# A change to a kernel

A Trainium2 kernel in raw Bass. Each change is traced through the code before it is run; then its result is given, and at the end why.

## The inputs

From the reference program:

~~~python
D_MODEL = 1024
BATCH = 1
SEQ = 256
DEPTH = 1
POOL_WINDOWS = (2, 4, 8, 16)
POOL_GROUPS = len(POOL_WINDOWS)
POOL_GROUP_DIM = D_MODEL // 8
POOL_WIDTH = POOL_GROUPS * POOL_GROUP_DIM
DN_HEAD_DIM = 128
DN_HEADS = D_MODEL // 128
DN_WIDTH = DN_HEADS * DN_HEAD_DIM
CONV_WIDTH = 4
CHUNK = 64
FFN_HIDDEN = ((8 * D_MODEL // 3) + 127) // 128 * 128
N_SUBLAYERS = 3
RMS_EPS = 1e-6
L2_EPS = 1e-6
MIX_IN_SIZES = (POOL_WIDTH, DN_WIDTH, DN_WIDTH, DN_WIDTH, DN_WIDTH, DN_HEADS, DN_HEADS, D_MODEL, D_MODEL)
MIX_IN_WIDTH = int(sum(MIX_IN_SIZES))
MIX_IN_SPLITS = tuple(int(s) for s in np.cumsum(MIX_IN_SIZES)[:-1])
DEPTH_2 = 2
N_ATTN_HEADS = 8
ATTN_HEAD_DIM = 64
ATTN_WIDTH = N_ATTN_HEADS * ATTN_HEAD_DIM
MOBA_BLOCK = 256
MOBA_TOPK = 3
Q_CHUNK = 16
CONV_WIDTH_2 = 512
CONV_K = 3
N_BRANCH = 2
SPLIT_SIZES = (ATTN_WIDTH, ATTN_WIDTH, ATTN_WIDTH, CONV_WIDTH_2, CONV_WIDTH_2, CONV_WIDTH_2, D_MODEL, D_MODEL)
IN_COLS = sum(SPLIT_SIZES)
PEER_HEADS = 8
def setup_inputs(seed=0):
    out = dict(first_inputs(seed))
    for name, value in second_inputs(seed + 1).items():
        if name != "x":
            out[name + "_2"] = value
    return out
def setup_inputs(seed=0):
    import zlib
    import numpy as np
    out = dict(_drawn_inputs(seed))
    spreads = {}
    factors = {'ada_b': 2.9, 'dn_norm_g': 3.818, 'norm2_g_2': 2.827, 'final_g_2': 2.902}
    for name, (base, spread) in spreads.items():
        noise = np.random.default_rng([zlib.crc32(name.encode()), seed]).standard_normal(out[name].shape)
        drawn = base * np.exp(spread * noise) if base else spread * noise
        out[name] = __import__('jax').numpy.asarray(drawn.astype(out[name].dtype))
    for name, factor in factors.items():
        out[name] = (out[name] * factor).astype(out[name].dtype)
    return out
~~~

## The kernel

This version passes the check below. Parts that the changes do not touch are left out, as marked.

~~~python
from contextlib import ExitStack
import numpy as np
import concourse.bass as bass
from concourse import mybir
ALU = mybir.AluOpType
ACT = mybir.ActivationFunctionType
F32 = mybir.dt.float32
F32R = mybir.dt.float32r
BF16 = mybir.dt.bfloat16
U32 = mybir.dt.uint32
AX = mybir.AxisListType.X
P = 128
T = 256
TT = T // P
D = 1024
DT = D // P
FFN = 2816
FT = FFN // P
POOL_WINDOWS = (2, 4, 8, 16)
NPOOL = len(POOL_WINDOWS)
PADP = 16
# ... lines 22 to 26 left out
LAYERS = 2
NKEYS = 128
TOPK = 16
PAIRS = HEADS * TOPK
HALF = NKEYS // 2
GROUP = 8
TURNS = T // GROUP
# ... lines 34 to 40 stand in the diff
N_CAND = 64
CAND_ROWS = ((0, 1, 16, 0), (1, 3, 8, 16), (4, 4, 4, 40), (8, 8, 1, 56))
N_ADA1, N_ADA2 = 72, 48
U_FFN1 = 0
N_FFN = 3 * FT
U_MIX = U_FFN1 + N_FFN
N_MIX = 52
U_POOLP = U_MIX + N_MIX
U_MIXO = U_POOLP + 4
U_FFN2 = U_MIXO + 16
U_L2 = U_FFN2 + N_FFN
O_QK, O_V, O_REST, O_OUT, O_WQ, O_SK, O_PEER = 0, 8, 12, 40, 56, 72, 74
N_L2 = O_PEER + 2 * NKEYS
# ... lines 54 to 106 left out
def build(nc, weights, ada_weights, crows, params, const1, const2, smallw, out):
    with ExitStack() as ctx:
        def sb(name, shape, dt=F32):
            return ctx.enter_context(nc.sbuf_tensor(name, shape, dt))
        sems = {}
        def sem(name):
            if name not in sems:
                sems[name] = ctx.enter_context(nc.semaphore(name))
# ... lines 115 to 121 stand in the diff
        act_hi = sb("act_hi", [P, 2, T], F32R)
        act_lo = sb("act_lo", [P, 2, T], F32R)
        arena = sb("arena", [P, ARENA])
        extra = sb("extra", [P, EXTRA])
        par = sb("par", [P, N_PAR])
        k1 = sb("k1", [P, N_K1])
        mod = sb("mod", [P, N_ADA1 + LAYERS * N_ADA2])
        nscale = sb("nscale", [P, 7 * 8])
# ... lines 130 to 134 left out
        acc = ctx.enter_context(nc.psum_tensor("acc", [P, 4, 512], F32))
        st = ctx.enter_context(nc.psum_tensor("st", [P, 4, 512], F32))
        acc_t = acc[:, :, :].rearrange("p b (u t) -> p (b u) t", u=2)
# ... lines 138 to 169 left out
        nh = ar(23816, DT, T)
# ... lines 171 to 231 left out
        c_part = [[a[:, 0, :], a[:, 1, :], h[:, 4, :], h[:, 5, :]] for a, h in ((act_hi, h_hi), (act_lo, h_lo))]
# ... lines 233 to 271 left out
        landed = [sem(f"landed{s}") for s in range(RING)]
        hi_ready = sem("w_hi_ready")
        taken = sem("w_taken")
# ... lines 275 to 278 left out
        used = sem("weights_used")
# ... lines 280 to 282 left out
        def nth(u):
            return u - U_FFN1 + 1
# ... lines 285 to 288 left out
        def plus(i, per, n):
            return n if i is None else i * per + n
# ... lines 291 to 312 left out
        def shift1(s):
            return mod[:, 24 * s:24 * s + 8]
# ... lines 315 to 318 left out
        def mod2(l, k):
            at = N_ADA1 + N_ADA2 * l + 8 * k
            return mod[:, at:at + 8]
        block = ctx.enter_context(nc.Block())
        @block.sync
        def _(sp):
# ... lines 325 to 327 left out
            def first_unit(k):
                sp.dma_start(ring[:, k, :], weights[k]).then_inc(landed[k], 16)
            sp.dma_start(c_row, crows[0]).then_inc(sem("c_in"), 16)
            first_ada(0, 6)
            sp.dma_start(x_t[:, :, :].rearrange("p a t -> p (a t)"), params[:, N_PAR:N_PAR + DT * T])\
              .then_inc(sem("x_in"), 16)
            first_ada(6, 11)
            first_unit(0)
# ... lines 336 to 343 stand in the diff
                    sp.dma_start(ring[:, s, :],
                                 weights[bass.ds(i * RING + s, 1), :, :].rearrange("a p n -> p (a n)"))\
                      .then_inc(landed[s], 16)
            for n in range(DT // 2):
                rows = nh[:, 2 * n:2 * n + 2, :].rearrange("p a t -> p (a t)")
                sp.wait_ge(sem("normed"), 2 * n + 2)
                sp.dma_start(out[:, 2 * n * T:2 * n * T + 2 * T], rows).then_inc(sem("out"), 16)
            sp.wait_ge(sem("out"), 16 * (DT // 2))
        @block.scalar
# ... lines 353 to 375 stand in the diff
            def split(name, before, src, n):
                for half in range(2):
                    t = slice(half * n // 2, (half + 1) * n // 2)
                    eng.wait_ge(sem(name + "_full"), before + half + 1)
# ... lines 380 to 395 stand in the diff
                        .then_inc(sem("norm_hi"), 1)
            eng.wait_ge(sem("zrow"), 1)
# ... lines 398 to 404 left out
            hi(U_FFN1)
            hi(U_FFN1 + 1)
            eng.wait_ge(sem("par_in"), 16)
            stage(eng, ST["ada"])
            def ffn(f):
                if f == 0:
                    eng.dma_start(k1[:, N_K1 - TT * T:N_K1], const1[:, N_K1 - TT * T:N_K1]).then_inc(sem("dist_in"), 16)
# ... lines 412 to 418 stand in the diff
                    eng.wait_ge(sem("act"), plus(i, 4, FT * f + j + 1))
                    nc_a.activation(act_hi[:, j % 2, :], act[:, j % 2, :], ACT.Copy).then_inc(sem("act_hi"), 1)
                def body(j, i=None, per=0):
                    silu((j + 1) % 2)
                    step(base + 3 + 3 * j, i, per)
# ... lines 424 to 427 left out
                    if j < FT - 2:
                        step(base + 5 + 3 * j, i, per)
# ... lines 430 to 432 left out
                upper(0)
                step(base + 2)
# ... lines 435 to 443 stand in the diff
                if p < 2:
                    dst = xp[:, 2 * p:2 * p + 2, PADP:PADP + T]
                else:
                    dst = qkv_raw[:, 2 * (p - 2):2 * (p - 1), 3:3 + T]
                    for t in (2 * p - 4, 2 * p - 3):
                        nc_a.activation(qkv[:, t, :], src[:, t % 2, :], ACT.Copy,
                                        scale=pc("conv_w", 24 * (CONV - 1) + t, 1))
                nc_a.activation(dst, src, ACT.Copy).then_inc(sem("proj_out"), 1)
# ... lines 452 to 516 left out
            for lv in range(1, LEVELS):
                for g in range(4):
                    eng.wait_ge(sem("lv_x"), 4 * lv + g + 1)
                    nc_a.activation(x_s[:, 4 * g:4 * g + 4, :], st[:, g, :].rearrange("p (a b) -> p a b", b=128),
                                    ACT.Copy).then_inc(sem("lv_xs"), 1)
# ... lines 522 to 524 left out
            def out_of(dst, src, name):
                nc_a.activation(dst, src.rearrange("p (a b) -> p a b", b=128), ACT.Copy).then_inc(sem(name), 1)
# ... lines 527 to 536 left out
            for m in range(4):
                eng.wait_ge(sem("o_psum"), m + 1)
                nc_a.activation(o_t[:, 2 * m:2 * m + 2, :], st[:, m, :].rearrange("p (u t) -> p u t", u=2),
                                ACT.Copy).then_inc(sem("o_t"), 1)
# ... lines 541 to 545 left out
            def o_upper(half):
                t = slice(4 * half, 4 * half + 4)
                eng.wait_ge(sem("o_full"), half + 1)
                nc_a.activation(h_hi[:, t, :], o_t[:, t, :], ACT.Copy).then_inc(sem("o_hi"), 1)
# ... lines 550 to 552 left out
            for k in range(15):
                if k == 14:
                    root_table()
                step(U_MIXO + k)
                if k in MIX_SPLIT:
                    t = MIX_SPLIT[k]
# ... lines 559 to 574 stand in the diff
                        dst = qk2[:, 2 * p:2 * p + 2, :]
                    elif p < 6:
                        dst = vt[:, 2 * p - 8:2 * p - 6, :]
                    elif p < 12:
                        dst = bch[:, 2 * p - 12:2 * p - 10, :]
                    else:
                        dst = (gc2, ga2)[(p - 12) // 4][:, 2 * ((p - 12) % 4):2 * ((p - 12) % 4) + 2, :]
                    nc_a.activation(dst, src, ACT.Copy).then_inc(sem("proj2"), 1)
# ... lines 583 to 589 left out
                for p in range(N_EARLY // 2):
                    steps(U + O_QK + 2 * p, 2)
                    evict(p)
                    if p == N_EARLY // 2 - 2:
                        eng.wait_ge(sem("v_tok"), l + 1)
                        nc_a.activation(v2, acc[:, 0:2, :], ACT.Copy).then_inc(sem("v2"), 1)
                        exps(0)
                def c_upper(half):
                    dst = act_hi[:, :, :] if half == 0 else h_hi[:, 4:6, :]
                    nc_a.activation(dst, yc[:, 2 * half:2 * half + 2, :], ACT.Copy).then_inc(sem("yc_hi"), 1)
                for h in range(AH):
# ... lines 601 to 607 left out
                    nc_a.activation(pt_b[h % 2], acc[:, h % 2, 0:384], ACT.Copy).then_inc(sem("pt"), 1)
# ... lines 609 to 612 left out
                    if h == AH - 1:
                        eng.wait_ge(used, nth(U + O_OUT - 1))
                        c_upper(1)
                    evict(N_EARLY // 2 + h)
                for m in range(2):
                    eng.wait_ge(sem("pv"), 8 * l + 4 * m + 4)
                    nc_a.activation(h_hi[:, 2 * m:2 * m + 2, :], acc[:, 2 + m, :].rearrange("p (u t) -> p u t", u=2),
                                    ACT.Copy).then_inc(sem("y_hi"), 1)
                for k in range(15):
# ... lines 622 to 626 left out
                        nc_a.activation(ga2, ga2, ACT.Sigmoid).then_inc(sem("gates2"), 1)
                    if k in MRG_SPLIT:
                        m = MRG_SPLIT[k]
# ... lines 630 to 638 stand in the diff
                                    ACT.Copy).then_inc(sem("qq"), 1)
                if l == 0:
                    eng.wait_ge(ada_taken, 8 * Q_LATE)
# ... lines 642 to 653 left out
                def gelu_of(n, i=None):
                    dst = experts[:, n, :] if i is None else \
                        experts[:, bass.ds(i * 4 + n, 1), :].rearrange("p a t -> p (a t)")
                    nc_a.activation(dst, st[:, u_bank(n), 0:T], ACT.Gelu_apprx_tanh).then_inc(sem("gelu"), 1)
# ... lines 658 to 676 left out
                nc_a.activation(gate_t, st[:, 3, 0:T], ACT.Copy).then_inc(sem("selt"), 1)
                def upper(n, i=None):
                    src = experts[:, n, :] if i is None else \
                        experts[:, bass.ds(i * 4 + n, 1), :].rearrange("p a t -> p (a t)")
                    nc_a.activation(act_hi[:, n % 2, :], src, ACT.Copy).then_inc(sem("gated_hi"), 1)
# ... lines 682 to 686 left out
                def v_half(first):
                    v_base = base + NKEYS
                    for n in range(first, first + HALF - 4):
                        eng.wait_ge(used, nth(v_base + n))
                        upper(n + 2)
                        step(v_base + n)
                    for n in range(first + HALF - 4, first + HALF):
                        if n + 2 < NKEYS:
                            eng.wait_ge(used, nth(v_base + n))
# ... lines 696 to 701 left out
                v_half(HALF)
                root_table()
# ... lines 704 to 724 stand in the diff
                    lo(u + 2, i, per)
                else:
                    eng.wait_ge(used, nth(u))
# ... lines 728 to 730 left out
            def split(name, before, src, n, at=0):
                for half in range(2):
                    t = slice(half * n // 2, (half + 1) * n // 2)
                    eng.wait_ge(sem(name + "_hi"), before + half + 1)
                    v.tensor_tensor(h_lo[:, t, :], src[:, t, :], h_hi[:, t, :], ALU.subtract)\
                        .then_inc(sem(name + "_lo"), 1)
# ... lines 737 to 743 stand in the diff
                def lower(t):
                    eng.wait_ge(sem("norm_hi"), DT * m + t + 1)
                    v.scalar_tensor_tensor(out=h_lo[:, t, :], in0=nh[:, t, :], scalar=b[:, t:t + 1],
                                           in1=h_hi[:, t, :], op0=ALU.add, op1=ALU.subtract)\
                        .then_inc(sem("norm_lo"), 1)
                for t in range(DT):
                    ins = v.scalar_tensor_tensor(out=dst[:, t, :], in0=x_t[:, t, :], scalar=a[:, t:t + 1], in1=rstd_of(n),
                                                 op0=ALU.mult, op1=ALU.mult)
                    ins.then_inc(sem("nh" if b is not None else "normed" if n == 8 else "x_tile"), 1)
                    if b is not None and t >= 2:
                        lower(t - 2)
# ... lines 755 to 762 stand in the diff
                    eng.wait_ge(ada_first_in[n], 16 if n >= N_FIRST - 2 else 32)
                    w = ada_first[:, n, :]
                elif late is not None:
                    m = late + n - 8 * (Q_LATE if late else Q_MIX)
                    w = ada_late[:, m % 2, :]
                    eng.wait_ge(ada_late_in[m % 2], plus(i, 16 * (per // 2), 16 * (m // 2 + 1)))
                else:
                    m = n - N_FIRST - (N_LATE if n >= 8 * Q_C2 else 0)
                    w = ada_ring[:, m % ADA_RING, :]
                    eng.wait_ge(ada_landed[m % ADA_RING], plus(i, 16 * (per // ADA_RING), 16 * (m // ADA_RING + 1)))
# ... lines 773 to 805 left out
            def add_to_x(gate, n, u):
                for t in range(DT):
                    if t < 6:
                        eng.wait_ge(sem("acc_bank"), 3 * n + t // 2 + 1)
                    else:
                        eng.wait_ge(used, nth(u))
                    ins = v.scalar_tensor_tensor(out=x_t[:, t, :], in0=acc_t[:, t, :], scalar=gate[:, t:t + 1],
                                                 in1=x_t[:, t, :], op0=ALU.mult, op1=ALU.add)
# ... lines 814 to 820 stand in the diff
                    v.tensor_tensor(act[:, b, :], gate_s[:, b, :], st[:, 2 + b, 0:T], ALU.mult).then_inc(sem("act"), 1)
                def lower(j, i=None):
                    eng.wait_ge(sem("act_hi"), plus(i, 4, FT * f + j + 1))
                    b = j % 2
                    v.tensor_tensor(act_lo[:, b, :], act[:, b, :], act_hi[:, b, :], ALU.subtract)\
# ... lines 826 to 855 left out
                u = base + N_FFN - 4
# ... lines 857 to 859 left out
                eng.wait_ge(used, nth(u + 1))
                mult(FT - 1)
                step(u + 1)
# ... lines 863 to 872 stand in the diff
                eng.wait_ge(sem("proj_out"), m + 3)
                for j in range(CONV - 1):
                    for t in (2 * m, 2 * m + 1):
                        w = pc("conv_w", 24 * j + t, 1)
                        ins = v.scalar_tensor_tensor(out=qkv[:, t, :], in0=qkv_raw[:, t, j:j + T], scalar=w,
                                                     in1=qkv[:, t, :], op0=ALU.mult, op1=ALU.add)
# ... lines 879 to 922 left out
            v.tensor_tensor(k_sc, g_end, g_col[:, 0, :], ALU.subtract).then_inc(sem("k_arg"), 1)
# ... lines 924 to 952 left out
            for g in range(NPOOL):
                eng.wait_ge(sem("ya0_hi"), 2 * (g // 2) + 2)
                v.scalar_tensor_tensor(out=h_lo[:, 4 + g, :], in0=acc[:, 2 + g // 2, (g % 2) * T:(g % 2) * T + T],
                                       scalar=pc("pool_scale", g, 1), in1=h_hi[:, 4 + g, :], op0=ALU.mult,
                                       op1=ALU.subtract).then_inc(sem("ya0_lo"), 1)
            ident4 = ident.unsqueeze(1).to_broadcast([P, 4, P])
            for g in range(4):
# ... lines 960 to 962 left out
                v.tensor_tensor(d_t[:, sl, :], ident4, off_t[0][:, sl, :], ALU.subtract).then_inc(sem("lv_d"), 1)
            for lv in range(1, LEVELS):
                for g in range(4):
# ... lines 966 to 971 left out
                    v.tensor_tensor(d_t[:, sl, :], d_t[:, sl, :],
                                    acc[:, b + 1, :].rearrange("p (a b) -> p a b", b=128),
                                    ALU.subtract).then_inc(sem("lv_d"), 1)
# ... lines 975 to 984 left out
            def pool_fill(k):
                step(U_POOLP + k)
                eng.wait_ge(used, nth(U_POOLP + k))
# ... lines 988 to 1008 left out
            def o_lower(half):
                t = slice(4 * half, 4 * half + 4)
                eng.wait_ge(sem("o_hi"), half + 1)
                v.tensor_tensor(h_lo[:, t, :], o_t[:, t, :], h_hi[:, t, :], ALU.subtract).then_inc(sem("o_lo"), 1)
# ... lines 1013 to 1018 left out
            for k in range(15):
                if k < 14:
                    step(U_MIXO + k)
                if k in DN_AT:
                    t = DN_AT.index(k)
                    eng.wait_ge(used, nth(U_MIXO + k))
                    v.tensor_tensor(g_dn[:, t, :], st[:, t % 4, 0:T], g_dn[:, t, :], ALU.mult).then_inc(sem("dn_gated"), 1)
                    eng.wait_ge(sem("dn_gated"), t + 1)
                    v.tensor_tensor(merged[:, t, :], merged[:, t, :], g_dn[:, t, :], ALU.add)\
                        .then_inc(sem("merged_full"), 1)
                if k in MIX_SPLIT:
                    t = MIX_SPLIT[k]
                    eng.wait_ge(sem("merged_hi"), t + 1)
                    v.tensor_tensor(mix_part[1][t], merged[:, t, :], mix_part[0][t], ALU.subtract)\
# ... lines 1033 to 1038 stand in the diff
            norm(3, pc("final_g"), None, x_t)
            scale2_of(0, 0)
# ... lines 1041 to 1047 stand in the diff
                    eng.wait_ge(sem("s_psum"), AH * l + h + 1)
                    link(v.scalar_tensor_tensor(out=s_b[b], in0=dist.rearrange("p (q s) -> p q s", q=2),
                                                scalar=-(2.0 ** (-8.0 * (h + 1) / AH)) * AHD ** 0.5,
                                                in1=st[:, b, :].rearrange("p (q s) -> p q s", q=2),
                                                op0=ALU.mult, op1=ALU.add))
# ... lines 1053 to 1083 left out
                def c_lower(half):
                    dst, hi_t = (act_lo[:, :, :], act_hi[:, :, :]) if half == 0 else (h_lo[:, 4:6, :], h_hi[:, 4:6, :])
                    eng.wait_ge(sem("yc_hi"), 2 * l + half + 1)
                    v.tensor_tensor(dst, yc[:, 2 * half:2 * half + 2, :], hi_t, ALU.subtract).then_inc(sem("yc_lo"), 1)
# ... lines 1088 to 1103 left out
                for m in range(2):
                    eng.wait_ge(sem("y_hi"), 2 * l + m + 1)
                    v.tensor_tensor(h_lo[:, 2 * m:2 * m + 2, :], acc[:, 2 + m, :].rearrange("p (u t) -> p u t", u=2),
                                    h_hi[:, 2 * m:2 * m + 2, :], ALU.subtract).then_inc(sem("y_lo"), 1)
                def gated(n, at, gates, t):
                    eng.wait_ge(used, nth(U + O_OUT + at))
# ... lines 1110 to 1112 left out
                for k in range(15):
# ... lines 1114 to 1122 left out
                    if k in AP_AT:
# ... lines 1124 to 1128 left out
                        v.tensor_tensor(ga2[:, sl, :], ga2[:, sl, :], gc2[:, sl, :], ALU.add).then_inc(sem("mrg2_full"), 1)
                    if k in MRG_SPLIT:
                        m = MRG_SPLIT[k]
                        eng.wait_ge(sem("mrg2_hi"), 4 * l + m + 1)
                        v.tensor_tensor(mrg_pair[1][m], ga2[:, 2 * m:2 * m + 2, :], mrg_pair[0][m], ALU.subtract)\
# ... lines 1134 to 1141 stand in the diff
                        dot(8 * Q_WQ + k)
                steps(U + O_SK, 2)
                eng.wait_ge(sem("scores"), 8 * l + 8)
# ... lines 1145 to 1180 left out
                v.tensor_tensor(ge_.rearrange("p (g k) -> p g k", k=TOPK), best,
                                best[:, :, 0:1].to_broadcast([P, 16, TOPK]), ALU.subtract).then_inc(sem("best_c"), 1)
# ... lines 1183 to 1235 left out
                def right(half, g, i=None):
                    n = 2 * TURNS * l + TURNS * half + g
                    b = g % 2
                    if n >= 2:
                        eng.wait_ge(sem("g_psum"), plus(i, 2, n - 1))
# ... lines 1241 to 1244 left out
                def weigh(half, g, i=None):
                    n = 2 * TURNS * l + TURNS * half + g
                    b = g % 2
                    eng.wait_ge(sem("hot_eq"), plus(i, 2, n + 1))
# ... lines 1249 to 1255 left out
                def multiply(half, g, i=None):
                    n = 2 * TURNS * l + TURNS * half + g
                    eng.wait_ge(sem("g_psum"), plus(i, 2, n + 1))
# ... lines 1259 to 1261 left out
                def lower(n, i=None):
                    eng.wait_ge(sem("gated_hi"), plus(i, 4, NKEYS * l + n + 1))
                    src = experts[:, n, :] if i is None else                         experts[:, bass.ds(i * 4 + n, 1), :].rearrange("p a t -> p (a t)")
                    v.tensor_tensor(act_lo[:, n % 2, :], src, act_hi[:, n % 2, :], ALU.subtract)                        .then_inc(sem("gated_lo"), 1)
# ... lines 1266 to 1335 left out
                for half in range(2):
                    if half == 0:
                        eng.wait_ge(sem("y_bank"), 3 * l + 2)
                    else:
                        eng.wait_ge(used, nth(v_base + NKEYS - 1))
# ... lines 1341 to 1345 left out
                for t in range(DT):
                    eng.wait_ge(sem("y_back"), DT * l + (t | 1) + 1)
                    v.scalar_tensor_tensor(out=x_t[:, t, :], in0=y_channels[t], scalar=mod2(l, 5)[:, t:t + 1],
# ... lines 1349 to 1354 stand in the diff
        def _(eng):
            link = linker(eng, "pool_chain")
# ... lines 1357 to 1369 left out
            def late_load(n, m, i=None):
                if m % N_LATE > 1:
                    eng.wait_ge(ada_taken, plus(i, 2, n - 1))
# ... lines 1373 to 1379 left out
            eng.wait_ge(sem("norm_lo"), 2 * DT)
# ... lines 1381 to 1387 left out
            for k in range(NPOOL):
                dst = (pool_a, pool_b)[k % 2]
# ... lines 1390 to 1398 left out
            g.tensor_tensor(pooled, pooled, xp[:, :, PADP:PADP + T], ALU.subtract).then_inc(sem("pooled"), 1)
# ... lines 1400 to 1456 left out
        def _(eng):
            mm = nc.tensor.matmul
# ... lines 1459 to 1465 stand in the diff
                eng.wait_ge(taken, plus(i, per, u + 1))
                for t in range(DT):
                    ins = mm(dst(t), w_lo[:, u % 2, t * P:(t + 1) * P], hi_t(t), start=False,
                             stop=last and (t == DT - 1 or not shared), skip_group_check=True)
                ins.then_inc(used, 1)
            def finish(u, lhs_t, rhs_t, first=False):
                eng.wait_ge(hi_ready, nth(u))
# ... lines 1473 to 1499 stand in the diff
                             stop=t == DT - 1, skip_group_check=True)
                ins.then_inc(used, 1)
            def rows_of(m):
                return lambda t, part_: (sem("norm_" + part_), DT * m + t + 1)
            def squares(n):
                for t in range(DT):
                    eng.wait_ge(sem("sq"), DT * n + t + 1)
                    for half in range(TT):
                        ins = mm(sums_of(n)[:, half * P:(half + 1) * P], nh[:, t, half * P:(half + 1) * P], ones,
                                 start=(t, half) == (0, 0), stop=t == DT - 1, skip_group_check=True)
                ins.then_inc(sem("sumsq"), 1)
                if n > 0:
                    keep_busy(2)
# ... lines 1513 to 1530 left out
            def clear_acc():
                for b in range(4):
                    mm(acc[:, b, :], zrow[0:1, :], zrow[0:1, :].unsqueeze(1).to_broadcast([1, 4, P]), start=True, stop=False,
                       skip_group_check=True)
# ... lines 1535 to 1539 left out
            def ffn(f):
# ... lines 1541 to 1545 left out
                def body(j, i=None, per=0):
                    up(base + 2 + 3 * j, (j + 1) % 2, i, per)
                    eng.wait_ge(sem("act_lo"), plus(i, 4, FT * f + j + 1))
# ... lines 1549 to 1573 left out
            def qk_sums(p):
                if p == 6:
                    eng.wait_ge(sem("k2_in"), 16)
                if p >= 6:
                    eng.wait_ge(sem("sq_qk"), p - 5)
                    for h in (2 * (p - 6), 2 * (p - 6) + 1):
                        ins = mm(acc[0:16, 3, 0:T], onecol[:, 15 - h:31 - h], sq_qk[:, h, :], start=h == 0, stop=h == 15,
                                 skip_group_check=True)
# ... lines 1582 to 1734 left out
            def summed(u, t, hi_t, lo_t):
                if t == 7:
                    finish(u, hi_t, lo_t)
                else:
                    product(u, lambda n: acc_t[:, n, :], lambda n: hi_t, lambda n: lo_t, first=t == 0)
            for k in range(16):
# ... lines 1741 to 1747 stand in the diff
                        tile(st[:, t % 4, 0:T], U_MIXO + k)
                else:
                    t = MIXO_AT.index(k)
                    eng.wait_ge(sem("merged_lo"), t + 1)
                    summed(U_MIXO + k, t, mix_part[0][t], mix_part[1][t])
            squares(2)
# ... lines 1754 to 1760 left out
            for l in range(LAYERS):
# ... lines 1762 to 1818 left out
                def first_tiles():
                    u = U + O_OUT
                    eng.wait_ge(hi_ready, nth(u + 1))
                    eng.wait_ge(taken, u + 2)
                    for half in range(2):
                        eng.wait_ge(sem("yc_lo"), 2 * l + half + 1)
                        for k in range(2):
                            for t in range(2):
# ... lines 1827 to 1835 stand in the diff
                            if half == 1:
                                ins.then_inc(used, 1)
# ... lines 1838 to 1860 left out
                for u in range(2):
                    n_u = U + O_SK + u
                    eng.wait_ge(taken, n_u + 1)
                    for t in range(TT):
                        for half in range(2):
# ... lines 1866 to 1871 left out
                            ins.then_inc(used if (t, half) == (1, 1) else sem("sk"), 1)
# ... lines 1873 to 1888 left out
                def token_gates(half, g, i=None):
                    n = 2 * TURNS * l + TURNS * half + g
                    eng.wait_ge(sem("hot_l"), plus(i, 2, n + 1))
                    eng.wait_ge(sem("hot_r"), plus(i, 2, n + 1))
                    if n >= 2:
                        eng.wait_ge(sem("g_mult"), plus(i, 2, n - 1))
# ... lines 1895 to 1918 left out
                def v_unit(n, i=None):
                    u, b = base + NKEYS + n, n % 2
                    eng.wait_ge(sem("gated_lo"), plus(i, 4, n_key + n + 1))
                    eng.wait_ge(hi_ready, plus(i, 4, nth(u)))
                    for t in range(TT):
# ... lines 1924 to 1930 stand in the diff
                    for t in range(TT):
                        for half in range(2):
                            ins = mm(acc[:, 2 * t + half, :], act_hi[:, b, t * P:(t + 1) * P],
                                     w_lo[:, u % 2, 512 * half:512 * half + 512], start=False, stop=False,
                                     skip_group_check=True)
                    ins.then_inc(used, 1)
                def last_v_unit():
                    u, b = base + 2 * NKEYS - 1, (NKEYS - 1) % 2
                    eng.wait_ge(sem("gated_lo"), n_key + NKEYS)
                    eng.wait_ge(hi_ready, nth(u))
                    eng.wait_ge(taken, u + 1)
                    for half in range(2):
# ... lines 1943 to 1949 stand in the diff
                turns(1, v_unit)
                for n in range(HALF, NKEYS - 1):
                    v_unit(n)
                last_v_unit()
                for t in range(DT):
# ... lines 1955 to 2003 left out
    for base, w_in, w_out in ((U_FFN1, "ffn1_w_in", "ffn1_w_out"), (U_FFN2, "ffn2_w_in", "ffn2_w_out")):
# ... lines 2005 to 2022 left out
        U = U_L2 + l * N_L2
# ... lines 2024 to 2035 left out
        base = U + O_PEER
# ... lines 2037 to 2039 left out
def kernel(**inputs):
# ... lines 2041 to 2046 left out
    cols = dict(ada_b=_columns(a["ada_b"]), b_ada2=_columns(a["b_ada_2"]),
# ... lines 2048 to 2064 left out
~~~

## The check

Each version is built for the chip and then run in the instruction-level simulator with its race detector on. The run must end, and the outputs must be finite and agree with the reference within bounds. A version can fail by a data race, a semaphore race, a deadlock, NaN or inf, wrong values, a read of memory that it has not written, or a refusal by the build. The simulator fills memory that was never written with NaN and refuses most reads of bytes that still belong to an earlier tile.

## Change 1, to the kernel above

~~~diff
--- before.py
+++ after.py
@@ -34,7 +34,7 @@
 assert 2 * TURNS == HALF and TURNS % 2 == 0
 NEG = -1e30
 UNIT = 1024
-RING = 4
+RING = 3
 EXP_BEFORE = 4
 PACE = 1475
 PICKS = 36
@@ -115,7 +115,7 @@
             return sems[name]
         ring = sb("ring", [P, RING, UNIT])
         x_t = sb("x_t", [P, DT, T])
-        w_hi = sb("w_hi", [P, 2, UNIT], F32R)
+        w_hi = sb("w_hi", [P, 3, UNIT], F32R)
         w_lo = sb("w_lo", [P, 2, UNIT], F32R)
         h_hi = sb("h_hi", [P, DT, T], F32R)
         h_lo = sb("h_lo", [P, DT, T], F32R)
@@ -336,8 +336,8 @@
             first_ada(11, 14)
             first_unit(1)
             first_ada(14, N_FIRST)
-            first_unit(2)
-            first_unit(3)
+            for k in range(2, RING):
+                first_unit(k)
             with sp.Fori(1, N_UNITS // RING) as i:
                 for s in range(RING):
                     sp.wait_ge(taken, i * RING + (s + 1 - RING))
@@ -353,23 +353,26 @@
         def _(eng):
             link = linker(eng, "act_chain")
             nc_a = nc.scalar
+            split_up = set()
             eng.dma_start(k1[:, 0:N_K1 - TT * T], const1[:, 0:N_K1 - TT * T]).then_inc(sem("k1_in"), 16)
             eng.dma_start(par[:, :], params[:, 0:N_PAR]).then_inc(sem("par_in"), 16)
             def hi(u, i=None, per=0):
+                if u in split_up:
+                    return
+                split_up.add(u)
                 eng.wait_ge(landed[u % RING], landed_count(u, i, per))
-                if u >= U_FFN1 + 2:
-                    eng.wait_ge(used, plus(i, per, nth(u - 2)))
+                if u >= U_FFN1 + 3:
+                    eng.wait_ge(used, plus(i, per, nth(u - 3)))
                 k = key_unit(u) if i is None else None
                 if k is not None:
                     nc_a.activation(keys[:, k, 0:UNIT // 2], ring[:, u % RING, 0:UNIT // 2], ACT.Copy)\
                         .then_inc(hi_ready, 1)
                 else:
-                    nc_a.activation(w_hi[:, u % 2, :], ring[:, u % RING, :], ACT.Copy).then_inc(hi_ready, 1)
+                    nc_a.activation(w_hi[:, u % 3, :], ring[:, u % RING, :], ACT.Copy).then_inc(hi_ready, 1)
             def step(u, i=None, per=0):
                 if u + 2 < N_UNITS:
                     hi(u + 2, i, per)
-                else:
-                    eng.wait_ge(used, nth(u))
+                eng.wait_ge(used, plus(i, per, nth(u)))
             def steps(u, n):
                 for k in range(n):
                     step(u + k)
@@ -380,16 +383,18 @@
                     nc_a.activation(h_hi[:, t, :], src[:, t, :], ACT.Copy).then_inc(sem(name + "_hi"), 1)
             def root_table():
                 nc_a.activation(spare[:, 0:1], kc("eps"), ACT.Sqrt)
-            def squares(n):
+            def squares(n, following=None):
+                if following is not None:
+                    hi(following + 1)
                 for t in range(DT):
                     if n > 0:
                         eng.wait_ge(sem("x_tile"), DT * (n - 1) + t + 1)
                     nc_a.activation(nh[:, t, :], x_t[:, t, :], ACT.Square).then_inc(sem("sq"), 1)
+                if following is not None:
+                    hi(following + 2)
                 eng.wait_ge(sem("sumsq"), n + 1)
                 nc_a.activation(std[:, :], sums_of(n)[:, 0:T:P], ACT.Sqrt, scale=1.0 / D, bias=kc("eps")).then_inc(sem("std"), 1)
-            def norm(m, shift, second=None):
-                if second is not None:
-                    hi(second)
+            def norm(m, shift):
                 for t in range(DT):
                     eng.wait_ge(sem("nh"), DT * m + t + 1)
                     nc_a.activation(h_hi[:, t, :], nh[:, t, :], ACT.Identity, bias=shift[:, t:t + 1])\
@@ -412,7 +417,7 @@
                     eng.dma_start(arena[:, K2_AT:K2_AT + N_K2], const2).then_inc(sem("k2_in"), 16)
                     eng.dma_start(arena[:, sw_at:sw_at + N_SMALLW], smallw).then_inc(sem("sw_in"), 16)
                 base = (U_FFN1, U_FFN2)[f]
-                norm((0, 2)[f], shift1(2 * f), None if f == 0 else base + 1)
+                norm((0, 2)[f], shift1(2 * f))
                 def silu(b):
                     nc_a.activation(gate_s[:, b, :], st[:, b, 0:T], ACT.Silu).then_inc(sem("silu_gate"), 1)
                 def upper(j, i=None):
@@ -435,9 +440,9 @@
                 for j in range(FT - 1):
                     body(j)
             ffn(0)
-            squares(1)
+            squares(1, U_MIX)
             stage(eng, ST["ffn0"])
-            norm(1, shift1(1), U_MIX + 1)
+            norm(1, shift1(1))
             for p in range(14):
                 steps(U_MIX + 2 * p, 2)
                 src = st[:, p % 4, :].rearrange("p (u t) -> p u t", u=2)
@@ -559,16 +564,16 @@
                     eng.wait_ge(sem("merged_full"), t + 1)
                     eng.wait_ge(used, nth(U_MIXO + k))
                     nc_a.activation(mix_part[0][t], merged[:, t, :], ACT.Copy).then_inc(sem("merged_hi"), 1)
-            squares(2)
+            squares(2, U_FFN2)
             stage(eng, ST["mix_out"])
             ffn(1)
-            squares(3)
+            squares(3, U_L2)
             stage(eng, ST["ffn1"])
             squares(4)
             stage(eng, ST["final1"])
             for l in range(LAYERS):
                 U = U_L2 + N_L2 * l
-                norm(3 + 2 * l, mod2(l, 0), U + O_QK + 1)
+                norm(3 + 2 * l, mod2(l, 0))
                 def evict(p):
                     src = st[:, p % 4 if p < 12 else 2 + p % 2, :].rearrange("p (u t) -> p u t", u=2)
                     if p < 4:
@@ -630,9 +635,9 @@
                         eng.wait_ge(sem("mrg2_full"), 4 * l + m + 1)
                         eng.wait_ge(used, nth(U + O_OUT + k))
                         nc_a.activation(mrg_pair[0][m], ga2[:, 2 * m:2 * m + 2, :], ACT.Copy).then_inc(sem("mrg2_hi"), 1)
-                squares(5 + 2 * l)
+                squares(5 + 2 * l, U + O_WQ)
                 stage(eng, ST[f"out{l}"])
-                norm(4 + 2 * l, mod2(l, 3), U + O_WQ + 1)
+                norm(4 + 2 * l, mod2(l, 3))
                 for p in range(8):
                     steps(U + O_WQ + 2 * p, 2)
                     nc_a.activation(qq[:, 2 * p:2 * p + 2, :], st[:, p % 4, :].rearrange("p (u t) -> p u t", u=2),
@@ -704,21 +709,27 @@
                 for half in range(2):
                     eng.wait_ge(sem("y_bank"), 3 * l + 2 * half + 1)
                     nc_a.activation(y_tok[:, half, :], acc[:, half, :], ACT.Copy).then_inc(sem("y_act"), 1)
-                squares(6 + 2 * l)
+                squares(6 + 2 * l, U + N_L2 if l + 1 < LAYERS else None)
                 stage(eng, ST[f"peer_d{l}"])
         @block.vector
         def _(eng):
             link = linker(eng, "dve_chain")
             v = nc.vector
+            split_down = set()
             v.memset(spare[:, :], 0.0)
             v.memset(zrow[:, :], 0.0).then_inc(sem("zrow"), 1)
             def lo(u, i=None, per=0):
+                if u in split_down:
+                    return
+                split_down.add(u)
                 eng.wait_ge(hi_ready, plus(i, per, nth(u)))
                 k = key_unit(u) if i is None else None
+                if u >= U_FFN1 + 2:
+                    eng.wait_ge(used, nth(u - 2))
                 if k is not None:
                     v.tensor_copy(keys[:, k, UNIT // 2:UNIT], ring[:, u % RING, UNIT // 2:UNIT]).then_inc(taken, 1)
                 else:
-                    v.tensor_tensor(w_lo[:, u % 2, :], ring[:, u % RING, :], w_hi[:, u % 2, :], ALU.subtract)\
+                    v.tensor_tensor(w_lo[:, u % 2, :], ring[:, u % RING, :], w_hi[:, u % 3, :], ALU.subtract)\
                         .then_inc(taken, 1)
             def step(u, i=None, per=0):
                 if u + 2 < N_UNITS:
@@ -737,7 +748,7 @@
             def inverted(n):
                 eng.wait_ge(sem("std"), n + 1)
                 v.reciprocal(rcol[:, :], std[:, :]).then_inc(sem("rcol"), 1)
-            def norm(n, a, b, dst, m=None, second=None):
+            def norm(n, a, b, dst, m=None):
                 if n > 0:
                     inverted(n)
                 eng.wait_ge(sem("rstd"), n + 1)
@@ -755,8 +766,6 @@
                 if b is not None:
                     lower(DT - 2)
                     lower(DT - 1)
-                if second is not None:
-                    lo(second)
             def dot(n, i=None, per=0):
                 late = 0 if 8 * Q_MIX <= n < 8 * Q_C2 else N_LATE if n >= 8 * Q_LATE else None
                 if n < N_FIRST:
@@ -814,7 +823,7 @@
                     ins.then_inc(sem("x_tile"), 1)
             def ffn(f):
                 base = (U_FFN1, U_FFN2)[f]
-                norm((0, 2)[f], nscale[:, 16 * f:16 * f + 8], shift1(2 * f), nh, (0, 2)[f], None if f == 0 else base + 1)
+                norm((0, 2)[f], nscale[:, 16 * f:16 * f + 8], shift1(2 * f), nh, (0, 2)[f])
                 def mult(j, i=None):
                     eng.wait_ge(sem("silu_gate"), plus(i, 4, FT * f + j + 1))
                     b = j % 2
@@ -863,10 +872,11 @@
                 lower(FT - 1)
                 add_to_x(half_gate[:, 8 * f:8 * f + 8], (0, 2)[f], base + N_FFN - 1)
                 lo(base + N_FFN)
+                lo(base + N_FFN + 1)
             ffn(0)
             scale1_of(1)
             stage(eng, ST["ffn0"])
-            norm(1, nscale[:, 8:16], shift1(1), nh, 1, U_MIX + 1)
+            norm(1, nscale[:, 8:16], shift1(1), nh, 1)
             v.memset(qkv_raw[:, :, 0:3], 0.0).then_inc(sem("pad"), 1)
             eng.wait_ge(sem("pad"), 1)
             def conv(m):
@@ -1033,6 +1043,7 @@
                         .then_inc(sem("merged_lo"), 1)
             add_to_x(gate1(1), 1, U_MIXO + 15)
             lo(U_FFN2)
+            lo(U_FFN2 + 1)
             stage(eng, ST["mix_out"])
             ffn(1)
             stage(eng, ST["ffn1"])
@@ -1041,7 +1052,7 @@
             stage(eng, ST["final1"])
             for l in range(LAYERS):
                 U = U_L2 + N_L2 * l
-                norm(4 + 2 * l, nscale[:, 24 + 16 * l:32 + 16 * l], mod2(l, 0), nh, 3 + 2 * l, U + O_QK + 1)
+                norm(4 + 2 * l, nscale[:, 24 + 16 * l:32 + 16 * l], mod2(l, 0), nh, 3 + 2 * l)
                 eng.wait_ge(sem("dist_in"), 16)
                 def largest(h):
                     b = h % 2
@@ -1134,8 +1145,9 @@
                             .then_inc(sem("mrg2_lo"), 1)
                 add_to_x(mod2(l, 2), 3 + l, U + O_OUT + 15)
                 lo(U + O_WQ)
+                lo(U + O_WQ + 1)
                 stage(eng, ST[f"out{l}"])
-                norm(5 + 2 * l, nscale[:, 32 + 16 * l:40 + 16 * l], mod2(l, 3), nh, 4 + 2 * l, U + O_WQ + 1)
+                norm(5 + 2 * l, nscale[:, 32 + 16 * l:40 + 16 * l], mod2(l, 3), nh, 4 + 2 * l)
                 for k in range(16):
                     step(U + O_WQ + k)
                     if l == 0 and k < 8:
@@ -1349,6 +1361,7 @@
                                            in1=x_t[:, t, :], op0=ALU.mult, op1=ALU.add).then_inc(sem("x_tile"), 1)
                 if l == 0:
                     lo(U_L2 + N_L2)
+                    lo(U_L2 + N_L2 + 1)
                 stage(eng, ST[f"peer_d{l}"])
             norm(8, pc("final_g2"), None, nh)
         @block.gpsimd
@@ -1459,7 +1472,7 @@
             def product(u, dst, hi_t, lo_t, i=None, per=0, first=False, last=False, shared=False):
                 eng.wait_ge(hi_ready, plus(i, per, nth(u)))
                 for t in range(DT):
-                    w = w_hi[:, u % 2, t * P:(t + 1) * P]
+                    w = w_hi[:, u % 3, t * P:(t + 1) * P]
                     start = first and (t == 0 if shared else t % 2 == 0)
                     mm(dst(t), w, hi_t(t), start=start, stop=False, skip_group_check=True)
                     mm(dst(t), w, lo_t(t), start=False, stop=False, skip_group_check=True)
@@ -1473,27 +1486,31 @@
                 eng.wait_ge(taken, u + 1)
                 for t in range(DT):
                     w = slice(t * P, (t + 1) * P)
-                    mm(acc_t[:, t, :], w_hi[:, u % 2, w], lhs_t, start=False, stop=False, skip_group_check=True)
-                    mm(acc_t[:, t, :], w_hi[:, u % 2, w], rhs_t, start=False, stop=False, skip_group_check=True)
+                    mm(acc_t[:, t, :], w_hi[:, u % 3, w], lhs_t, start=False, stop=False, skip_group_check=True)
+                    mm(acc_t[:, t, :], w_hi[:, u % 3, w], rhs_t, start=False, stop=False, skip_group_check=True)
                     ins = mm(acc_t[:, t, :], w_lo[:, u % 2, w], lhs_t, start=False, stop=True, skip_group_check=True)
                     if t % 2 == 1:
                         ins.then_inc(used if t == DT - 1 else sem("acc_bank"), 1)
-            def first_two(u, dsts, comes, one_bank):
+            def first_two(u, dsts, comes, one_bank, both_low=True):
                 eng.wait_ge(hi_ready, nth(u + 1))
-                eng.wait_ge(taken, u + 1)
+                eng.wait_ge(taken, u + (2 if both_low else 1))
                 for t in range(DT):
                     w = slice(t * P, (t + 1) * P)
                     eng.wait_ge(*comes(t, "hi"))
                     for k in range(2):
-                        mm(dsts[k], w_hi[:, (u + k) % 2, w], h_hi[:, t, :], start=t == 0 and not (one_bank and k),
+                        mm(dsts[k], w_hi[:, (u + k) % 3, w], h_hi[:, t, :], start=t == 0 and not (one_bank and k),
                            stop=False, skip_group_check=True)
                     eng.wait_ge(*comes(t, "lo"))
                     for k in range(2):
-                        mm(dsts[k], w_hi[:, (u + k) % 2, w], h_lo[:, t, :], start=False, stop=False,
+                        mm(dsts[k], w_hi[:, (u + k) % 3, w], h_lo[:, t, :], start=False, stop=False,
                            skip_group_check=True)
-                    ins = mm(dsts[0], w_lo[:, u % 2, w], h_hi[:, t, :], start=False, stop=t == DT - 1,
-                             skip_group_check=True)
-                ins.then_inc(used, 1)
+                    for k in range(2 if both_low else 1):
+                        ins = mm(dsts[k], w_lo[:, (u + k) % 2, w], h_hi[:, t, :], start=False, stop=t == DT - 1,
+                                 skip_group_check=True)
+                        if t == DT - 1:
+                            ins.then_inc(used, 1)
+                if both_low:
+                    return
                 eng.wait_ge(taken, u + 2)
                 for t in range(DT):
                     ins = mm(dsts[1], w_lo[:, (u + 1) % 2, t * P:(t + 1) * P], h_hi[:, t, :], start=False,
@@ -1741,7 +1758,8 @@
                 if k in DN_AT:
                     t = DN_AT.index(k)
                     if t == 0:
-                        first_two(U_MIXO, [st[:, 0, 0:T], st[:, 1, 0:T]], lambda t, part_: (sem("o_" + part_), t // 4 + 1), False)
+                        first_two(U_MIXO, [st[:, 0, 0:T], st[:, 1, 0:T]], lambda t, part_: (sem("o_" + part_), t // 4 + 1), False,
+                                  both_low=False)
                     elif t > 1:
                         if t >= 4:
                             eng.wait_ge(sem("dn_gated"), t - 3)
@@ -1827,9 +1845,9 @@
                                 for n in (2 * half, 2 * half + 1):
                                     w = slice((4 * t + n) * P, (4 * t + n + 1) * P)
                                     dst = st[:, k, t * T:(t + 1) * T]
-                                    mm(dst, w_hi[:, (u + k) % 2, w], c_part[0][n], start=(t, n) == (0, 0), stop=False,
+                                    mm(dst, w_hi[:, (u + k) % 3, w], c_part[0][n], start=(t, n) == (0, 0), stop=False,
                                        skip_group_check=True)
-                                    mm(dst, w_hi[:, (u + k) % 2, w], c_part[1][n], start=False, stop=False,
+                                    mm(dst, w_hi[:, (u + k) % 3, w], c_part[1][n], start=False, stop=False,
                                        skip_group_check=True)
                                     ins = mm(dst, w_lo[:, (u + k) % 2, w], c_part[0][n], start=False, stop=(t, n) == (1, 3),
                                              skip_group_check=True)
@@ -1924,7 +1942,7 @@
                         for act_part in (act_hi, act_lo):
                             for half in range(2):
                                 mm(acc[:, 2 * t + half, :], act_part[:, b, t * P:(t + 1) * P],
-                                   w_hi[:, u % 2, 512 * half:512 * half + 512],
+                                   w_hi[:, u % 3, 512 * half:512 * half + 512],
                                    start=n == 0 and i is None and act_part is act_hi, stop=False,
                                    skip_group_check=True)
                     eng.wait_ge(taken, plus(i, 4, u + 1))
@@ -1943,7 +1961,8 @@
                         for t in range(TT):
                             cols = slice(512 * half, 512 * half + 512)
                             for act_part, w in ((act_hi, w_hi), (act_lo, w_hi), (act_hi, w_lo)):
-                                ins = mm(acc[:, 2 * t + half, :], act_part[:, b, t * P:(t + 1) * P], w[:, u % 2, cols],
+                                ins = mm(acc[:, 2 * t + half, :], act_part[:, b, t * P:(t + 1) * P],
+                                         w[:, u % (3 if w is w_hi else 2), cols],
                                          start=False, stop=w is w_lo, skip_group_check=True)
                             ins.then_inc(used if (half, t) == (1, 1) else sem("y_bank"), 1)
                 turns(0, lambda n, i=None: u_tile(HALF + n, i), selected)
~~~

### Trace

1. Hunks in order.
- `RING` 4→3; `w_hi` grows from 2 to 3 slots; `ring` shrinks by one slot.
- SP: the prologue loads units up to `RING-1`.
- ACT: `hi` gains the set `split_up`, waits `used` for u-3 and writes slot `u % 3`. `step` always waits `used` for u. `squares` takes `following` and splits two units early. `norm` loses `second`. Calls follow for U_MIX, U_FFN2, U_L2, U+O_WQ and U+N_L2.
- DVE: `lo` gains `split_down` and a wait on `used` for u-2. `norm` loses `second`, and a second `lo` follows each `add_to_x` (and the layer end).
- PE: `w_hi` is indexed `% 3`. `first_two` gains `both_low`, False only for U_MIXO.

2. Counts and space. N_FFN = 66, so U_MIX = 66, U_POOLP = 118, U_MIXO = 122, U_FFN2 = 138, U_L2 = 204. N_L2 = 74+256 = 330, and U_L2 + 2*330 = 864 units. 864/3 = 288 exactly, so `sp.Fori(1, N_UNITS // RING)` leaves no tail. `ring` gives back 4096 bytes per partition and `w_hi` takes 4096: the sum is unchanged.

3. SP ring. The prologue loads units 0, 1, 2. At i=1, s=0 (unit 3) the wait is `taken >= 1`, meaning `lo(0)` is done. At the end, i=287, s=2 (unit 863) waits 861, meaning `lo(860)`, the same slot. `lo` waits `hi_ready`, so both readers of the slot have finished. Each `landed[s]` has one DMA in flight, since the next is issued only after the previous landing was consumed. `landed_count` is left out.

4. Is `w_hi` slot u%3 overwritten while read? Its previous non-key occupant is u-3 or older. `eng.wait_ge(used, plus(i, per, nth(u - 3)))` waits for count u-2, PE's completion of u-3. In `product` and `finish` that PE increment follows a wait on `taken` for the same unit, so DVE's read of `w_hi` is also past. Trips: `hi(3)` waits count 1; `hi(66)` waits 64; `hi(863)` waits 861. The Trainium skill's tensor engine page says matmuls complete in program order, so an increment on the last matmul covers earlier reads.

5. Is `w_lo` slot u%2 still safe now that `hi` waits only for u-3? Formerly DVE inherited the u-2 wait through `hi_ready`. The added `eng.wait_ge(used, nth(u - 2))` restores it with the same count, so no new blocking is added relative to before.

6. `step` on ACT. Before, `hi(u+2)` waited `used` for u; now `hi(u+2)` waits u-1 and the explicit line waits u. ACT still passes `step(u)` only after unit u, so evictions after it (`steps(U_MIX + 2 * p, 2)` then the copy of `st`) keep their order. When `split_up` skips `hi(u+2)`, the explicit wait still stands.

7. Does the 3-slot ring starve ACT? `hi(u+2)` needs the landing of u+2, which needs `lo(u-1)`. Previously `step(u)` waited for PE to finish u, which needed `lo(u)`: a stronger requirement. No new cycle in the steady state.

8. The early splits must keep unit order, as `hi_ready` is a count. In ffn the last body, j=20, runs `step(base + 63)`; `hi(base+66)` is due at the step for base+64, which is in a left-out line. The old `norm` called `hi` for U_MIX+1 next, so U_MIX was already split. For U_FFN2: k=14 gives `step(136)` and `hi(138)`. The set keeps a later step from splitting 68 again.

9. Early splits, deadlock question. `squares(1, U_MIX)`: `hi(67)` waits `used` count 65 (unit 64) and the landing of 67, which needs `lo(64)`. `hi(68)` waits count 66 (unit 65) and `lo(65)`. PE runs unit 65 before its `squares`, and DVE's `add_to_x` already waits that unit, so `x_tile` and `hi(68)` both complete. Then `sumsq` comes. DVE's new `lo(67)` needs `hi(67)`, which ACT issues at the top of `squares`, before any `x_tile` wait. `hi(68)` needs nothing DVE does after `lo(67)`. No cycle.

10. Same at the other sites. U_FFN2: `hi(139)` waits unit 136, `hi(140)` unit 137; DVE steps to k=13 have done `lo(137)`. U_L2: `squares(3, U_L2)` feeds `lo(base + N_FFN + 1)` of ffn(1). O_WQ follows `add_to_x(..., U + O_OUT + 15)`. Layer end: `squares(6 + 2 * l, U + N_L2 ...)` pairs with DVE's `if l == 0` block; for l=1 it is None, and no unit 864 is touched.

11. `first_two` with `both_low`. It now waits `taken >= u+2` before any matmul. Does `lo(u+1)` depend on `used` for u? It waits `nth(u - 1)` only, already met. For U_MIX, U_L2 and O_WQ it now precedes DVE's norm. For U_FFN1 the call is left out, but `lo(1)` has no `used` wait and the norm does not need this group's output, so it arrives either way. At t=7 k=0 increments `used`, then k=1: unit order is kept. Starts are unchanged: with `one_bank`, only k=0 carries `start`, so k=1 is not cleared later, which matches the PSUM page's rule of one clear per shared bank. For U_MIXO, `both_low=False` runs k=0 and then the old second loop: the old program.

12. PE's wait on `hi_ready` may also have been ordering PSUM reuse. Unit following+2 is now split before the norm. PE reaches it only after `first_two`, which waits for all eight `norm_hi` and `norm_lo` values; those follow every DVE `rstd_of` read. The bank order is preserved there.

13. Do other readers of `w_hi` remain at `% 2`? The printed ones, `lo`, `product`, `finish`, `first_two`, `first_tiles`, `v_unit` and `last_v_unit` (which picks 3 or 2 by `w is w_hi`), all moved. `keep_busy` and `u_tile` bodies are left out.

14. The parameters `i` and `per=4` raise a question: in a runtime loop of 4 units, `u % 3` would rotate and the unadorned `nth(u - 2)` would be stale. The printed weight traffic is unrolled: `for j in range(FT - 1): body(j)` and `v_half`'s `step(v_base + n)` pass no `i`. Only SP shows a `Fori`, with period RING. `turns` is left out, so this closes only as far as printed lines go.

15. Operands: F32R `w_hi` slots keep dtype and partitions; all new waits use counts from a single incrementing engine. The riskiest new access is ACT's early write of `w_hi` slot (following+2)%3, closed by the `nth(u - 3)` wait. No printed fault was met; the forecast is a pass, with residual doubt on the left-out `turns`.

Verdict before the run: it passes the check (chance of passing: 80 in 100).

### Result

The version passed the check. It also gave the right result on a Trainium2 chip.

## Why change 1 passed

A near version failed with a data race:

~~~text
PsumBankConflict: PSUM bank conflict (core 0): Activation READ(st) and the earlier PE WRITE(st) both use PSUM bank 4, partitions 0-31, and nothing orders them: the earlier instruction is PE instruction #65 and engine Activation is only synchronized with PE instructions through #30.
Prior Instruction I-11439 :  PE Matmult wait:S[norm_hi]>=6 out=[dt.float32@st_set:[[2048, 128], [1, 256]]] in=[dt.float32r@h_hi_set+1280:[[2048, 128], [1, 256]], dt.float32r@w_hi_set+640:[[3072, 128], [1, 128]]] start_tensor_calc=False stop_tensor_calc=False tile_size=(128, 128) tile_position=(0, 0) 
[cut]
~~~

From that version to this one:

~~~diff
--- before.py
+++ after.py
@@ -373,6 +373,5 @@
                 if u + 2 < N_UNITS:
                     hi(u + 2, i, per)
-                else:
-                    eng.wait_ge(used, nth(u))
+                eng.wait_ge(used, plus(i, per, nth(u)))
             def steps(u, n):
                 for k in range(n):
~~~

Reusing `w_hi` every third unit relaxes the wait in `hi` to `eng.wait_ge(used, plus(i, per, nth(u - 3)))`. Formerly `step(u)` called `hi(u+2)`, whose wait on `used` also showed ACT that PE had finished unit u. ACT's reads of `st` after `step` leaned on that. With three slots `hi(u+2)` proves only unit u-1, and `hi(2)` waits for no `used` at all. The unconditional `eng.wait_ge(used, plus(i, per, nth(u)))` in `step` puts the proof back, also when `split_up` skips the split.

The near version waits so only when no unit is left to split. Its message names an ACT read of `st` in bank 4 against PE #65, with ACT synchronized only through #30. That matmul waits `norm_hi` >= 6 and reads `w_hi` at offset 640: t = 5, slot 0. It is likely unit 0 in `first_two`, and the reader is likely `silu` of `st[:, 0, 0:T]`; the message names no source line for it.

DVE's side is kept by `eng.wait_ge(used, nth(u - 2))` in `lo`. The rule comes from the PSUM page and the message: two engines may not touch one bank and quadrant unordered.

The trace in hindsight. The forecast was right. Step 6 decided it: `hi(u+2)` now proves only u-1, and the explicit line waits u, so the evictions of `st` keep their order. That is the very line the near version lacks. Recounted and holding: unit 863 waits 861, `hi(66)` waits 64, `hi(68)` waits count 66, 864 = 3*288. Step 15 names the early `w_hi` write as the riskiest access, while the near run broke at the `st` read of step 6. Steps 8, 11, 12, 13 and 14 leaned in part on left-out lines (ffn's steps, the `first_two` calls, `keep_busy`, `u_tile`, `turns`). The pass settles those doubts for this version in the simulator; the right chip result is given separately.

To carry over. When a buffer gets more slots and its reuse wait is loosened, list what else that wait ordered, such as another engine's PSUM reads, and check that each has its own wait for the same unit.
